# A change to a kernel

A Trainium2 kernel in raw Bass for eight cores. Each change is traced through the code before it is run; then its result is given, and at the end why.

## The inputs

From the reference program:

~~~python
D_MODEL = 1024
BATCH = 2
SEQ = 16384
DEPTH = 4
N_MIXERS = 2
N_A = (DEPTH + 1) // 2
N_B = DEPTH // 2
CONV_WIDTH = 31
CONV_INNER = D_MODEL
POOL_INNER = D_MODEL
POOL_WINDOWS = (2, 4, 8, 16)
POOL_GROUPS = len(POOL_WINDOWS)
POOL_GC = POOL_INNER // POOL_GROUPS
RMS_EPS = 1e-6
LN_EPS = 1e-5
def setup_inputs(seed: int = 0) -> dict:
    key = jax.random.key(seed)
    ks = jax.random.split(key, 16)
    D, EA, EB = D_MODEL, CONV_INNER, POOL_INNER
    nrm = jax.random.normal
    f32 = jnp.float32
    return {
        "x": nrm(ks[0], (BATCH, SEQ, D), f32),
        "norm_g": 1.0 + 0.05 * nrm(ks[1], (DEPTH, D), f32),
        "final_g": 1.0 + 0.05 * nrm(ks[2], (D,), f32),
        "conv_w_in": nrm(ks[3], (N_A, D, 3 * EA), f32) * D ** -0.5,
        "conv_dw": nrm(ks[4], (N_A, CONV_WIDTH, EA), f32) * CONV_WIDTH ** -0.5,
        "conv_dw_b": 0.02 * nrm(ks[5], (N_A, EA), f32),
        "conv_ln_g": 1.0 + 0.05 * nrm(ks[6], (N_A, EA), f32),
        "conv_ln_b": 0.02 * nrm(ks[7], (N_A, EA), f32),
        "conv_w_out": nrm(ks[8], (N_A, EA, D), f32) * EA ** -0.5,
        "pool_w_in": nrm(ks[9], (N_B, D, 2 * EB), f32) * D ** -0.5,
        "pool_w_grp": nrm(ks[10], (N_B, POOL_GROUPS, POOL_GC, POOL_GC), f32) * POOL_GC ** -0.5,
        "pool_b_grp": 0.02 * nrm(ks[11], (N_B, EB), f32),
        "pool_scale": 1.0 + 0.1 * nrm(ks[12], (N_B, EB), f32),
        "pool_w_out": nrm(ks[13], (N_B, EB, D), f32) * EB ** -0.5,
    }
~~~

## The kernel

This version passes the check below. Parts that the changes do not touch are left out, as marked.

~~~python
import numpy as np
import concourse.bass as bass
import concourse.mybir as mybir
from concourse.bass_utils import run_bass_kernel_spmd
from contextlib import ExitStack
F32 = mybir.dt.float32
BF16 = mybir.dt.bfloat16
ALU = mybir.AluOpType
AF = mybir.ActivationFunctionType
NCORES = 8
D = 1024
NQ = 8
SEQ = 16384
TOK_PER_CORE = 4096
HALO = 128
# ... lines 16 to 18 left out
NT = 3
P = 8
S = 176
TT = P * S
S0 = (0, 64, 128)
LEN = (64, 64, 48)
N = (512, 512, 384)
XOFF = (0, 4096, 8192)
# ... lines 27 to 29 left out
HC = 4
# ... lines 31 to 37 stand in the diff
P_BG = 72
# ... lines 39 to 47 left out
def w_fold(j, i):
    return 96 + 10 * j + i
NW = 116
def layer(g):
    return g // NLAY, g % NLAY, (g % NLAY) // 2
def is_conv(g):
    return (g % NLAY) % 2 == 0
def conv_no(g):
    return 2 * (g // NLAY) + (g % NLAY) // 2
RING = []
PLACE = {}
EVICT = {}
EVENTS = {}
def _ring(kind, *key):
    PLACE[(kind,) + key] = len(RING)
# ... lines 63 to 72 stand in the diff
            for c in range(3):
                for qq in range(2):
                    _ring("a", g, qq, c)
                    _ring("b", g, qq, c)
            for qq in range(2, NQ):
# ... lines 78 to 85 stand in the diff
                    _ring("u", g, h, b)
# ... lines 87 to 95 left out
def _piece(key, source, place):
    PIECE[key] = len(PIECES)
    PIECES.append((source, PLACE[place]))
def _make_pieces():
    for g in range(NG):
        j = layer(g)[2]
        if is_conv(g):
# ... lines 103 to 112 stand in the diff
        for e in range(NQ):
            _piece((g, "Z", e), ("w", w_conv(j, 16 + e) if is_conv(g) else w_pool(j, e)), ("z", g, 2, e))
# ... lines 115 to 119 left out
def hn_no(g, c):
    return 8 * (3 * g + c)
def build_program():
    nc = bass.Bass("TRN2", target_bir_lowering=False, dynamic_dma_scratch_size=8192)
    x_d = nc.dram_tensor("x", [128, NT, 8 * TT], F32, kind="ExternalInput").ap()
    w_d = nc.dram_tensor("w", [NW, 128, 1024], F32, kind="ExternalInput").ap()
# ... lines 126 to 136 stand in the diff
            return es.enter_context(nc.sbuf_tensor(name, shape, dt))
        def sem(name):
            return es.enter_context(nc.semaphore(name))
        x_sb = [sb(f"x{c}", [128, NQ, N[c]], F32) for c in range(3)]
        slot = [sb(f"slot{i}", [128, NQ, 512], BF16) for i in range(4)]
        vreg = sb("vreg", [128, 8 * TT], BF16)
        u_sb = [sb(f"u{i}", [128, P, US], BF16) for i in range(2)]
        uph = [sb(f"uph{i}", [128, 8, US], BF16) for i in range(2)]
        vph = [sb(f"vph{i}", [128, 8, S], BF16) for i in range(2)]
        sqph = sb("sqph", [128, 8, S], BF16)
# ... lines 147 to 159 stand in the diff
        prm = sb("prm_sb", [128, NPRM], F32)
        PM = sb("PM", [128, 13, 128], BF16)
        ones = sb("ones", [128, 128], BF16)
        epsr = sb("epsr", [128, 1], F32)
        zero1 = sb("zero1", [128, 1], F32)
        bs = sb("bs", [128, 16], F32)
        ps = [es.enter_context(nc.psum_tensor(f"ps{i}", [128, 512], F32)) for i in range(8)]
        v_ch = vreg[:].rearrange("r (q p s) -> r q p s", q=NQ, p=P)
        uT = vreg[:].rearrange("r (b c) -> r b c", b=NB)
# ... lines 169 to 181 stand in the diff
        d_u = [sem(f"d_u{i}") for i in range(2)]
        d_uph = [sem(f"d_uph{i}") for i in range(2)]
        d_vw = [sem(f"d_vw{i}") for i in range(2)]
        d_v = [sem(f"d_v{i}") for i in range(8)]
        d_band = [sem(f"d_band{i}") for i in range(2)]
        d_prev = [sem(f"d_prev{j}") for j in range(2)]
        d_st = [sem(f"d_st{i}") for i in range(4)]
# ... lines 189 to 193 left out
        def sz(g, c):
# ... lines 195 to 208 stand in the diff
            def free_bank(kind, *key):
                n = PLACE[(kind,) + key]
                if n >= 4:
                    kind, count = RING[n - 4]
                    q.wait_ge(evict_sem[kind], count)
                return ps[n % 4]
            def weights(*key):
                n = PIECE[key]
                q.wait_ge(d_w[n % NS], 16 * (n // NS + 1))
            def wslot(*key):
                return PIECE[key] % NS
# ... lines 220 to 258 left out
            def stat(g, e):
# ... lines 260 to 265 left out
                for gr in range(8):
                    first, end = e == 0 and gr == 0, e == NQ - 1 and gr == 7
                    q.matmul(out=ps[7][:, 0:S], lhsT=PM[:, 12, :], rhs=vph[e % 2][:, gr, :], start=first, stop=end,
                             skip_group_check=True)
# ... lines 270 to 289 stand in the diff
                o, w = free_bank("z", g, c, e), wslot(g, "Z", e)
                for k in range(NQ):
                    mm = q.matmul(out=o[:, 0:N[c]], lhsT=wr[:, w, k * 128:k * 128 + 128], rhs=hn(g, c)[:, k, :],
# ... lines 293 to 307 left out
            def pool(g, c, e):
# ... lines 309 to 319 left out
                for i in range(LEN[c] // 16):
# ... lines 321 to 326 left out
                    if left:
                        lt = uT[:, b - 1, :] if b else prevT[j][:, :]
                        mm = q.matmul(out=o, lhsT=lt[:, e * 128:e * 128 + 128], rhs=PM[:, 4 + e // 2, :],
                                      start=False, stop=True)
                mm.then_inc(m_pool, 1)
            def proj_o(g, c, e):
                if c == 0:
                    weights(g, "O", e)
                o, w = free_bank("o", g, c, e), wslot(g, "O", e)
# ... lines 336 to 342 stand in the diff
                mm.then_inc(m_p, 1)
            q.wait_ge(g_const, 1)
            for g in range(NG):
                t, L, j = layer(g)
                if is_conv(g):
# ... lines 348 to 358 left out
                    for e in range(2, NQ):
                        for c in range(3):
# ... lines 361 to 369 stand in the diff
                            proj_z(g, c, e)
# ... lines 371 to 393 left out
        def scalar_program(q):
            def square_x(t, L, c, e):
                n = rms_no(t, L, c)
                if e == 0 and n:
                    q.wait_ge(m_rms, n)
                if L == 0:
                    if e % 4 == 0:
                        q.wait_ge(d_x[c][e // 4], 16 * (t + 1))
                else:
                    q.wait_ge(v_x, 24 * (4 * t + L - 1) + 8 * c + e + 1)
                q.activation(out=sq[:, e, 0:N[c]], in_=x_sb[c][:, e, :], func=AF.Square).then_inc(a_sq, 1)
# ... lines 405 to 434 stand in the diff
                q.wait_ge(m_stat, n)
                q.activation(out=sqph[:], in_=vph[e % 2][:], func=AF.Square).then_inc(a_vsq, 1)
            def ln_root(g):
                n = conv_no(g)
                q.wait_ge(m_stat, 8 * n + 8)
                q.activation(out=s1[:], in_=ps[7][:, 0:S], func=AF.Square).then_inc(a_mu2, 1)
# ... lines 441 to 454 stand in the diff
                q.activation(out=uT[:, b, h * 512:h * 512 + 512], in_=bank("u", g, h, b)[:, :],
                             func=AF.Copy).then_inc(a_uT, 1)
            q.wait_ge(g_const, 1)
            q.wait_ge(d_prm, 16)
            for g in range(NG):
                t, L, j = layer(g)
                if L == 0:
# ... lines 462 to 465 left out
                    root(t, 0, 0)
# ... lines 467 to 472 stand in the diff
                            if L == 0 and c == 0:
                                root(t, 0, 1 + e)
                                if e == 0:
                                    for k in range(NQ):
                                        square_x(t, 0, 2, k)
# ... lines 478 to 486 stand in the diff
                            silu_z(g, c, e)
                            if c == 0 and e == 0:
                                square_v(g, 6)
                            if c == 0 and e == 1:
# ... lines 491 to 503 stand in the diff
                            copy_u(g, h, b)
# ... lines 505 to 516 left out
        def vector_program(q):
            def norm(g, c, ks=range(NQ)):
                t, L, _ = layer(g)
                n = rms_no(t, L, c)
                for k in ks:
# ... lines 522 to 529 stand in the diff
                n = rms_no(t, 4, c)
                for k in ks:
                    if k == 0:
                        q.wait_ge(a_r, n + 1)
# ... lines 534 to 538 left out
                    q.scalar_tensor_tensor(out=fst[:, k * N[c]:(k + 1) * N[c]], in0=x_sb[c][:, k, :],
                                           scalar=pcol(P_GAIN + 32 + k), in1=rr[n % 2][:, 0:N[c]],
                                           op0=ALU.mult, op1=ALU.mult).then_inc(v_fin, 1)
            def next_norm(t, L, c, ks):
                if L == 3:
                    final(t, c, ks)
# ... lines 545 to 567 stand in the diff
                    q.wait_ge(m_stat, 8 * n + e - 1)
                    q.wait_ge(d_vw[w], 16 * (4 * n + e // 2))
                for h in range(4):
# ... lines 571 to 573 left out
                    q.tensor_tensor(out=vph[w][:, 2 * h:2 * h + 2, :],
# ... lines 575 to 591 stand in the diff
                q.scalar_tensor_tensor(out=s2[:], in0=ps[7][:, S:2 * S], scalar=LN_EPS, in1=s1[:],
                                       op0=ALU.add, op1=ALU.subtract).then_inc(v_var, 1)
                q.wait_ge(a_lnr, n + 1)
# ... lines 595 to 619 stand in the diff
                q.wait_ge(a_sz, EVICT[("z", g, c, e)])
                q.scalar_tensor_tensor(out=sz(g, c)[:, e, :], in0=ps[4 + m % 3][:, 0:N[c]],
                                       scalar=bs[:, j * 8 + e:j * 8 + e + 1], in1=sz(g, c)[:, e, :],
                                       op0=ALU.add, op1=ALU.mult).then_inc(v_pg, 1)
# ... lines 624 to 635 stand in the diff
            q.tensor_tensor(out=bs[:], in0=prm[:, P_BG:P_BG + 16], in1=prm[:, P_SC:P_SC + 16],
                            op=ALU.mult).then_inc(v_bs, 1)
            q.wait_ge(v_bs, 1)
            q.wait_ge(g_const, 1)
            for g in range(NG):
                t, L, j = layer(g)
                if is_conv(g):
# ... lines 643 to 652 left out
                                norm(g, 2)
# ... lines 654 to 674 stand in the diff
                        for e in range(NQ):
# ... lines 676 to 688 left out
        def gpsimd_program(q):
            def load(*key):
                n = PIECE[key]
                (src, i), place = PIECES[n][0], None
                if n >= NS:
                    q.wait_ge(m_p, PIECES[n - NS][1] + 1)
                if src == "w":
                    piece = w_d[i]
                else:
                    j, i = i
                    if key[0] < NLAY:
                        for k in range(4):
                            q.wait_ge(d_st[k], 32 * (j + 1))
                    piece = wps[j, i].rearrange("r k c -> r (k c)")
                q.dma_start(out=wr[:, n % NS, :], in_=piece).then_inc(d_w[n % NS], 16)
            def build(n, e):
                w = e % 2
                if 8 * n + e >= 2:
                    q.wait_ge(m_conv, 4 * (8 * n + e - 1))
                q.wait_ge(d_band[w], 16 * (4 * n + e // 2 + 1))
                q.tensor_tensor(out=cw[w][:].rearrange("r g (c i) -> r g c i", i=P),
                                in0=band[w][:].rearrange("r (g i) -> r g i", i=P).unsqueeze(2)
                                .to_broadcast([128, 8 * NJ, 16, P]),
# ... lines 712 to 798 stand in the diff
                    q.wait_ge(v_fin, 24 * (t - 1) + 8 * c + 4 * i + 4)
                h = 4 * N[c]
                q.dma_start(out=x_sb[c][:, 4 * i:4 * i + 4, :].rearrange("r k n -> r (k n)"),
                            in_=x_d[:, t, XOFF[c] + i * h:XOFF[c] + i * h + h]).then_inc(d_x[c][i], 16)
# ... lines 803 to 810 left out
                q.dma_start(out=band[e % 2][:], in_=band_d[n % 2, e]).then_inc(d_band[e % 2], 16)
# ... lines 812 to 817 stand in the diff
                n, w = conv_no(g), e % 2
                q.wait_ge(d_u[w], 16 * (4 * n + e // 2 + 1))
# ... lines 820 to 826 left out
            def v_in(g, e):
# ... lines 828 to 837 left out
                q.dma_start(out=v_ch[:, e, :, :].rearrange("r p s -> r (p s)"),
                            in_=vd[e].rearrange("g (c p) s -> (g c) (p s)", p=P)).then_inc(d_v[e], 16)
            def ln_rows(g):
# ... lines 841 to 853 stand in the diff
                            in_=stage[:, (8 * j + k) % 4, :, :]).then_inc(d_st[k % 4], 16)
            q.dma_start(out=prm[:], in_=prm_d[:]).then_inc(d_prm, 16)
# ... lines 856 to 858 left out
            load_band(0, 1)
# ... lines 860 to 866 stand in the diff
                    n = conv_no(g)
# ... lines 868 to 875 left out
                    u_in(g, 1)
# ... lines 877 to 888 stand in the diff
                    v_in(g, 7)
# ... lines 890 to 895 stand in the diff
                    q.wait_ge(m_pool, 24 * (n - 1) + 8)
                    q.wait_ge(a_uT, 22 * n)
# ... lines 898 to 928 left out
def _prep_core_inputs(c, x, common):
    b, s0 = c // 4, (c % 4) * TOK_PER_CORE
    xc = np.zeros((NT * TT, D), np.float32)
    start = s0 == 0
    if start:
# ... lines 934 to 943 stand in the diff
    pm = np.zeros((128, 13, 128), np.float32)
    tt = np.arange(128)
    for gi, w in enumerate(WINDOWS):
# ... lines 947 to 951 left out
        for kind, m in ((0, band / w - eye), (1, (dprev < w).astype(np.float32) / w), (2, band / cnt[None, :] - eye)):
# ... lines 953 to 962 left out
def kernel(x, norm_g, final_g, conv_w_in, conv_dw, conv_dw_b, conv_ln_g, conv_ln_b, conv_w_out,
# ... lines 964 to 966 left out
    for l in range(4):
# ... lines 968 to 974 stand in the diff
# ... lines 975 to 980 left out
        for p in range(P):
            for i in range(NJ):
                for p2 in range(P):
# ... lines 984 to 990 stand in the diff
        pout = np.asarray(pool_w_out[j], np.float32)
# ... lines 992 to 1008 left out
    out = np.empty((2, SEQ, D), np.float32)
# ... lines 1010 to 1018 stand in the diff
~~~

## The check

Each version is built for the chip and then run in the instruction-level simulator with its race detector on. The run must end, and the outputs must be finite and agree with the reference within bounds. A version can fail by a data race, a semaphore race, a deadlock, NaN or inf, wrong values, a read of memory that it has not written, or a refusal by the build. The simulator fills memory that was never written with NaN and refuses most reads of bytes that still belong to an earlier tile.

## Change 1, to the kernel above

~~~diff
--- before.py
+++ after.py
@@ -31,7 +31,7 @@
 US = S + HC
 NLAY = 4
 NG = NLAY * NT
-NS = 14
+NS = 16
 P_GAIN = 0
 P_LNG = 40
 P_LNB = 56
@@ -63,10 +63,9 @@
     EVENTS[kind] = EVENTS.get(kind, 0) + 1
     EVICT[(kind,) + key] = EVENTS[kind]
     RING.append((kind, EVENTS[kind]))
-def _fold(j):
-    for k in range(8):
-        for h in range(2):
-            _ring("fold", j, k, h)
+FOLD = {}
+for _i in range(16):
+    FOLD.setdefault((4 + (_i >= 9), (_i // 3 if _i < 9 else (_i - 9) // 3)), []).append((_i // 2, _i % 2))
 def _make_ring():
     for g in range(NG):
         if is_conv(g):
@@ -78,8 +77,9 @@
                 for c in range(3):
                     _ring("a", g, qq, c)
                     _ring("b", g, qq, c)
-                if g == 0 and qq in (3, 5):
-                    _fold((qq - 3) // 2)
+                    if g in (0, 2):
+                        for k, h in FOLD.get((qq, c), ()):
+                            _ring("fold", g // 2, k, h)
         else:
             for h in range(2):
                 for b in range(NB):
@@ -103,10 +103,9 @@
             for qq in range(NQ):
                 for part in range(2):
                     _piece((g, "A", qq, part), ("w", w_conv(j, 2 * qq + part)), ("ab"[part], g, qq, 2))
-                if g == 0 and qq in (3, 5):
-                    f = (qq - 3) // 2
+                if g in (0, 2) and qq == 3:
                     for i in range(10):
-                        _piece((g, "F", f, i), ("w", w_fold(f, i)), ("fold", f, 7, 1))
+                        _piece((g, "F", i), ("w", w_fold(j, i)), ("fold", j, 7, 1))
         else:
             for i in range(8):
                 _piece((g, "U", i), ("p", (j, i)), ("u", g, i // 4, NB - 1))
@@ -126,11 +125,11 @@
     band_d = nc.dram_tensor("band", [2, 8, 128, 8 * NJ * 8], F32, kind="ExternalInput").ap()
     prm_d = nc.dram_tensor("prm", [128, NPRM], F32, kind="ExternalInput").ap()
     pm_d = nc.dram_tensor("pm", [128, 13 * 128], F32, kind="ExternalInput").ap()
-    scr_d = nc.dram_tensor("scr", [128, 2048], F32, kind="ExternalInput").ap()
+    scr_d = nc.dram_tensor("scr", [2, 128, 1024], F32, kind="ExternalInput").ap()
     out_d = nc.dram_tensor("out", [128, NT, 8 * TT], F32, kind="ExternalOutput").ap()
     ud = nc.dram_tensor("ud", [8, 8, 128, US], BF16, kind="Internal").ap()
     vd = nc.dram_tensor("vd", [8, 8, 128, S], BF16, kind="Internal").ap()
-    lnd = nc.dram_tensor("lnd", [2, 8, S], F32, kind="Internal").ap()
+    lnd = nc.dram_tensor("lnd", [2 * TT], F32, kind="Internal").ap()
     wps = nc.dram_tensor("wps", [2, 8, 128, 2, 512], BF16, kind="Internal").ap()
     with ExitStack() as es:
         def sb(name, shape, dt):
@@ -147,13 +146,12 @@
         cw = [sb(f"cw{i}", [128, 8 * NJ, 128], BF16) for i in range(2)]
         wr = sb("wr", [128, NS, 1024], BF16)
         sq = sb("sq", [128, NQ, 512], BF16)
-        tmp = [sb(f"tmp{i}", [128, 512], F32) for i in range(3)]
-        lnl = sb("lnl", [128, 512], F32)
+        tmp = [sb(f"tmp{i}", [128, 2, 512], F32) for i in range(2)]
         rr = [sb(f"rr{i}", [128, 512], F32) for i in range(2)]
         s1 = sb("s1", [128, S], F32)
         s2 = sb("s2", [128, S], F32)
         rst = sb("rst", [128, 2, S], F32)
-        rb = sb("rb", [128, 2 * TT], F32)
+        rb = [sb(f"rb{c}", [128, 2, N[c]], F32) for c in range(3)]
         band = [sb(f"band{i}", [128, 8 * NJ * 8], F32) for i in range(2)]
         hist = [sb(f"hist{j}", [128, NQ, P, HC], BF16) for j in range(2)]
         prevT = [sb(f"prevT{j}", [128, D], BF16) for j in range(2)]
@@ -169,13 +167,15 @@
         fst = vreg[:].bitcast(F32)[:, 0:4096]
         stage = slot[3][:].rearrange("r k n -> r (k n)").rearrange("r (i h c) -> r i h c", i=4, h=2)
         m_rms, m_p, m_conv, m_stat, m_pool = map(sem, ("m_rms", "m_p", "m_conv", "m_stat", "m_pool"))
-        a_sq, a_lg, a_r, a_tanh, a_sz, a_uT, a_vsq, a_mu2, a_lnl, a_lnr, a_y = map(
-            sem, ("a_sq", "a_lg", "a_r", "a_tanh", "a_sz", "a_uT", "a_vsq", "a_mu2", "a_lnl", "a_lnr", "a_y"))
+        a_sq, a_lg, a_r, a_tanh, a_sz, a_uT, a_vsq, a_mu2, a_lnl, a_lnr, a_y, a_hi, a_ho = map(
+            sem, ("a_sq", "a_lg", "a_r", "a_tanh", "a_sz", "a_uT", "a_vsq", "a_mu2", "a_lnl", "a_lnr", "a_y", "a_hi", "a_ho"))
         v_bs, v_hn, v_fin, v_u, v_ph, v_fold, v_var, v_nmr, v_n1, v_n2, v_gate, v_pg, v_add, v_x = map(
             sem, ("v_bs", "v_hn", "v_fin", "v_u", "v_ph", "v_fold", "v_var", "v_nmr", "v_n1", "v_n2", "v_gate", "v_pg",
                   "v_add", "v_x"))
         g_const, g_cw = map(sem, ("g_const", "g_cw"))
-        d_prm, d_pm, d_sc, d_lnw, d_ln = map(sem, ("d_prm", "d_pm", "d_sc", "d_lnw", "d_ln"))
+        d_prm, d_pm, d_sc = map(sem, ("d_prm", "d_pm", "d_sc"))
+        d_lnw = [sem(f"d_lnw{c}") for c in range(3)]
+        d_ln = [sem(f"d_ln{c}") for c in range(3)]
         d_w = [sem(f"d_w{i}") for i in range(NS)]
         d_x = [[sem(f"d_x{c}_{i}") for i in range(2)] for c in range(3)]
         d_o = [sem(f"d_o{c}") for c in range(3)]
@@ -195,14 +195,18 @@
             return slot[(2 * g + c + 3) % 4][:, :, 0:N[c]]
         def ph(ap, c):
             return ap.rearrange("r (p s) -> r p s", p=P)
+        def phases(ap):
+            return ap.rearrange("r (s p) -> r p s", p=P)
         def intime(ap):
-            return ap.rearrange("r (s p) -> r p s", p=P)
-        def across(ap):
             return ap.rearrange("r (p s) -> r s p", p=P)
+        def half(n):
+            return tmp[n // 2 % 2][:, n % 2, :]
         def vv(e, c):
             return v_ch[:, e, :, S0[c]:S0[c] + LEN[c]]
-        def rrow(i, c):
-            return rb[:, i * TT:(i + 1) * TT].rearrange("r (p s) -> r p s", p=P)[:, :, S0[c]:S0[c] + LEN[c]]
+        def vv2(e, c):
+            return v_ch[:, e:e + 2, :, S0[c]:S0[c] + LEN[c]]
+        def row2(i, c):
+            return rb[c][:, i, :].rearrange("r (p s) -> r p s", p=P).unsqueeze(1).to_broadcast([128, 2, P, LEN[c]])
         def bank(kind, *key):
             return ps[PLACE[(kind,) + key] % 4]
         def tensor_program(q):
@@ -270,20 +274,19 @@
                     mm = q.matmul(out=ps[7][:, S:2 * S], lhsT=PM[:, 12, :], rhs=sqph[:, gr, :], start=False, stop=end,
                                   skip_group_check=True)
                 mm.then_inc(m_stat, 1)
-            def fold(j):
-                for i in range(10):
-                    weights(0, "F", j, i)
-                for k in range(8):
-                    for h in range(2):
-                        o = free_bank("fold", j, k, h)
-                        for gi in (2 * h, 2 * h + 1):
-                            for kk in range(2):
-                                mm = q.matmul(out=o[:, (gi % 2) * 256:(gi % 2) * 256 + 256],
-                                              lhsT=wr[:, wslot(0, "F", j, 2 * gi + kk), k * 128:k * 128 + 128],
-                                              rhs=wr[:, wslot(0, "F", j, 8 + gi // 2),
-                                                     (gi % 2) * 512 + kk * 256:(gi % 2) * 512 + kk * 256 + 256],
-                                              start=(kk == 0), stop=(kk == 1))
-                        mm.then_inc(m_p, 1)
+            def fold(j, k, h):
+                if k == 0 and h == 0:
+                    for i in range(10):
+                        weights(2 * j, "F", i)
+                o = free_bank("fold", j, k, h)
+                for gi in (2 * h, 2 * h + 1):
+                    for kk in range(2):
+                        mm = q.matmul(out=o[:, (gi % 2) * 256:(gi % 2) * 256 + 256],
+                                      lhsT=wr[:, wslot(2 * j, "F", 2 * gi + kk), k * 128:k * 128 + 128],
+                                      rhs=wr[:, wslot(2 * j, "F", 8 + gi // 2),
+                                             (gi % 2) * 512 + kk * 256:(gi % 2) * 512 + kk * 256 + 256],
+                                      start=(kk == 0), stop=(kk == 1))
+                mm.then_inc(m_p, 1)
             def proj_z(g, c, e):
                 if c == 0:
                     weights(g, "Z", e)
@@ -336,7 +339,10 @@
                 n = conv_no(g) if is_conv(g) else conv_no(g - 1)
                 for k in range(NQ):
                     if e == 0:
-                        q.wait_ge(v_gate if is_conv(g) else v_pg, 24 * n + 8 * c + k + 1)
+                        if is_conv(g):
+                            q.wait_ge(v_gate, 12 * n + 4 * c + k // 2 + 1)
+                        else:
+                            q.wait_ge(v_pg, 24 * n + 8 * c + k + 1)
                     rhs = vv(k, c) if is_conv(g) else sz(g, c)[:, k, :]
                     mm = q.matmul(out=o[:, 0:N[c]], lhsT=wr[:, w, k * 128:k * 128 + 128], rhs=rhs,
                                   start=(k == 0), stop=(k == NQ - 1))
@@ -361,9 +367,10 @@
                             proj_ab(g, e, c)
                             if c == 1 and e >= 3:
                                 stat(g, e - 3)
+                            if g in (0, 2):
+                                for k, h in FOLD.get((e, c), ()):
+                                    fold(j, k, h)
                         conv(g, e - 2)
-                        if g == 0 and e in (3, 5):
-                            fold((e - 3) // 2)
                     conv(g, 6)
                     for c in range(3):
                         for e in range(NQ):
@@ -405,30 +412,42 @@
             def root(t, L, c):
                 n = rms_no(t, L, c)
                 q.wait_ge(m_rms, n + 1)
-                q.activation(out=lnl[:, 0:N[c]], in_=ps[7][:, 0:N[c]], func=AF.Ln, bias=epsr[:, 0:1],
-                             scale=1.0).then_inc(a_lg, 1)
-                q.wait_ge(a_lg, n + 1)
                 if n >= 2:
                     tt, ll = divmod((n - 2) // 3, 5)
                     if ll == 4:
                         q.wait_ge(v_fin, 24 * tt + 8 * ((n - 2) % 3) + 8)
                     else:
                         q.wait_ge(v_hn, hn_no(4 * tt + ll, (n - 2) % 3) + 8)
-                q.activation(out=rr[n % 2][:, 0:N[c]], in_=lnl[:, 0:N[c]], func=AF.Exp, bias=zero1[:, 0:1],
-                             scale=-0.5).then_inc(a_r, 1)
+                r = rr[n % 2][:, 0:N[c]]
+                q.activation(out=r, in_=ps[7][:, 0:N[c]], func=AF.Ln, bias=epsr[:, 0:1], scale=1.0).then_inc(a_lg, 1)
+                q.wait_ge(a_lg, n + 1)
+                q.activation(out=r, in_=r, func=AF.Exp, bias=zero1[:, 0:1], scale=-0.5).then_inc(a_r, 1)
             def tanh_b(g, e, c):
                 n = EVICT[("b", g, e, c)]
                 q.wait_ge(m_p, PLACE[("b", g, e, c)] + 1)
-                if n > 3:
-                    q.wait_ge(v_u, n - 3)
-                q.activation(out=tmp[n % 3][:, 0:N[c]], in_=bank("b", g, e, c)[:, 0:N[c]], func=AF.Tanh,
+                if n > 4:
+                    q.wait_ge(v_u, n - 4)
+                q.activation(out=ph(half(n)[:, 0:N[c]], c), in_=phases(bank("b", g, e, c)[:, 0:N[c]]), func=AF.Tanh,
                              scale=0.5).then_inc(a_tanh, 1)
+            def history_in(g, e):
+                n, w, j = conv_no(g), e % 2, layer(g)[2]
+                if 4 * n + e // 2:
+                    q.wait_ge(d_u[w], 16 * (4 * n + e // 2))
+                    q.wait_ge(a_ho, max(8 * n + e - 1, 0) if 8 * n + e >= 2 else 0)
+                q.activation(out=u_sb[w][:, :, 0:HC], in_=hist[j][:, e, :, :], func=AF.Copy).then_inc(a_hi, 1)
+            def history_out(g, e):
+                w, j = e % 2, layer(g)[2]
+                q.wait_ge(v_u, EVICT[("a", g, e, 2)])
+                q.activation(out=hist[j][:, e, :, :], in_=u_sb[w][:, :, S:S + HC], func=AF.Copy).then_inc(a_ho, 1)
             def silu_z(g, c, e):
-                if g == 0 and c == 0 and e == 0:
+                if g in (0, 2) and c == 0 and e == 0:
                     for i in range(4):
-                        q.wait_ge(d_st[i], 64)
+                        q.wait_ge(d_st[i], 32 * (g // 2 + 1))
                 q.wait_ge(m_p, PLACE[("z", g, c, e)] + 1)
-                q.activation(out=sz(g, c)[:, e, :], in_=bank("z", g, c, e)[:, 0:N[c]], func=AF.Silu).then_inc(a_sz, 1)
+                o, z = sz(g, c)[:, e, :], bank("z", g, c, e)[:, 0:N[c]]
+                if is_conv(g):
+                    o, z = ph(o, c), phases(z)
+                q.activation(out=o, in_=z, func=AF.Silu).then_inc(a_sz, 1)
             def square_v(g, e):
                 n = 8 * conv_no(g) + e
                 q.wait_ge(v_ph, 4 * n + 4)
@@ -441,14 +460,15 @@
                 q.wait_ge(v_var, n + 1)
                 q.activation(out=s1[:], in_=s2[:], func=AF.Ln, bias=zero1[:, 0:1], scale=1.0).then_inc(a_lnl, 1)
                 q.wait_ge(a_lnl, n + 1)
-                q.wait_ge(d_lnw, 16 * n)
+                for c in range(3):
+                    q.wait_ge(d_lnw[c], 16 * n)
                 q.activation(out=rst[:, 0, :], in_=s1[:], func=AF.Exp, bias=zero1[:, 0:1],
                              scale=-0.5).then_inc(a_lnr, 1)
             def silu_v(g, c, e):
                 j = layer(g)[2]
-                n = 24 * conv_no(g) + 8 * c + e
-                q.wait_ge(v_n2, n + 1)
-                q.activation(out=vv(e, c), in_=ph(tmp[n % 3][:, 0:N[c]], c), func=AF.Silu,
+                m = 12 * conv_no(g) + 4 * c + e // 2
+                q.wait_ge(v_n2, m + 1)
+                q.activation(out=vv(e, c), in_=ph(tmp[m % 2][:, e % 2, 0:N[c]], c), func=AF.Silu,
                              bias=pcol(P_LNB + j * 8 + e), scale=pcol(P_LNG + j * 8 + e)).then_inc(a_y, 1)
             def copy_u(g, h, b):
                 q.wait_ge(m_p, PLACE[("u", g, h, b)] + 1)
@@ -467,6 +487,8 @@
                     for e in range(NQ):
                         square_x(t, 0, 1, e)
                 if is_conv(g):
+                    history_in(g, 0)
+                    history_in(g, 1)
                     for c in range(3):
                         for e in range(2):
                             tanh_b(g, e, c)
@@ -478,9 +500,16 @@
                             elif c == 0 and e == 0:
                                 root(t, L, 2)
                     for e in range(2, NQ):
+                        if e == 2:
+                            history_out(g, 0)
                         for c in range(3):
+                            if c == 1:
+                                history_out(g, e - 1)
+                            if c == 0:
+                                history_in(g, e)
                             tanh_b(g, e, c)
                         square_v(g, e - 2)
+                    history_out(g, 7)
                     ys = [(c, e) for c in range(3) for e in range(NQ)]
                     for c in range(3):
                         for e in range(NQ):
@@ -491,13 +520,16 @@
                                 square_v(g, 7)
                             if c == 0 and e == 3:
                                 ln_root(g)
-                            if 8 * c + e >= 12:
-                                silu_v(g, *ys[8 * c + e - 12])
-                    for i in range(12, 16):
-                        silu_v(g, *ys[i])
-                    for e in range(NQ):
-                        silu_v(g, 2, e)
+                            if 8 * c + e >= 11:
+                                silu_v(g, *ys[8 * c + e - 11])
+                    silu_v(g, 1, 5)
+                    for e in range(0, NQ, 2):
                         square_x(t, L + 1, 0, e)
+                        square_x(t, L + 1, 0, e + 1)
+                        silu_v(g, *ys[14 + e])
+                        silu_v(g, *ys[15 + e])
+                    silu_v(g, 2, 6)
+                    silu_v(g, 2, 7)
                 else:
                     for h in range(2):
                         for b in range(NB):
@@ -522,8 +554,6 @@
                     if k == 0:
                         q.wait_ge(a_r, n + 1)
                     o, xk, r = hn(g, c)[:, k, :], x_sb[c][:, k, :], rr[n % 2][:, 0:N[c]]
-                    if L % 2:
-                        o, xk, r = o.rearrange("r (s p) -> r s p", p=P), across(xk), across(r)
                     q.scalar_tensor_tensor(out=o, in0=xk, scalar=pcol(P_GAIN + L * 8 + k),
                                            in1=r, op0=ALU.mult, op1=ALU.mult).then_inc(v_hn, 1)
             def final(t, c, ks=range(NQ)):
@@ -545,23 +575,15 @@
                 else:
                     norm(4 * t + L + 1, c, ks)
             def make_u(g, e, c):
-                j = layer(g)[2]
-                n, w, m = EVICT[("b", g, e, c)], e % 2, 4 * conv_no(g) + e // 2
-                if c == 0:
-                    if m:
-                        q.wait_ge(d_u[w], 16 * m)
-                    hj = hist[j][:, e, :, :]
-                    q.scalar_tensor_tensor(out=u_sb[w][:, :, 0:HC], in0=hj, scalar=1.0, in1=hj, op0=ALU.mult,
-                                           op1=ALU.max)
+                n, w, m = EVICT[("b", g, e, c)], e % 2, 8 * conv_no(g) + e
+                if c == 0 and m >= 2:
+                    q.wait_ge(d_u[w], 16 * (m // 2))
+                    q.wait_ge(a_ho, m - 1)
                 q.wait_ge(a_tanh, n)
                 q.scalar_tensor_tensor(out=u_sb[w][:, :, HC + S0[c]:HC + S0[c] + LEN[c]],
-                                       in0=ph(tmp[n % 3][:, 0:N[c]], c), scalar=1.0,
-                                       in1=ph(bank("a", g, e, c)[:, 0:N[c]], c), op0=ALU.add,
+                                       in0=ph(half(n)[:, 0:N[c]], c), scalar=1.0,
+                                       in1=phases(bank("a", g, e, c)[:, 0:N[c]]), op0=ALU.add,
                                        op1=ALU.mult).then_inc(v_u, 1)
-                if c == 2:
-                    q.wait_ge(v_u, n)
-                    ue = u_sb[w][:, :, S:S + HC]
-                    q.scalar_tensor_tensor(out=hist[j][:, e, :, :], in0=ue, scalar=1.0, in1=ue, op0=ALU.mult, op1=ALU.max)
             def evict_v(g, e):
                 j, n, w = layer(g)[2], conv_no(g), e % 2
                 if 8 * n + e >= 2:
@@ -575,17 +597,14 @@
                                     in0=ps[4 + m % 3][:, 0:2 * S].rearrange("r (g s) -> r g s", g=2),
                                     in1=prm[:, c0:c0 + 2].unsqueeze(2).to_broadcast([128, 2, S]),
                                     op=ALU.add).then_inc(v_ph, 1)
-            def evict_fold(j):
-                if j == 0:
-                    q.wait_ge(d_sc, 16)
-                for k in range(8):
-                    if 8 * j + k >= 4:
-                        q.wait_ge(d_st[k % 4], 16 * ((8 * j + k) // 4))
-                    for h in range(2):
-                        q.wait_ge(m_p, PLACE[("fold", j, k, h)] + 1)
-                        q.tensor_tensor(out=stage[:, (8 * j + k) % 4, h, :], in0=bank("fold", j, k, h)[:, :],
-                                        in1=rb[:, j * 1024 + h * 512:j * 1024 + h * 512 + 512],
-                                        op=ALU.mult).then_inc(v_fold, 1)
+            def evict_fold(j, k, h):
+                if k == 0 and h == 0:
+                    q.wait_ge(d_sc, 16 * (j + 1))
+                if h == 0 and 8 * j + k >= 4:
+                    q.wait_ge(d_st[k % 4], 16 * ((8 * j + k) // 4))
+                q.wait_ge(m_p, PLACE[("fold", j, k, h)] + 1)
+                q.tensor_tensor(out=stage[:, k % 4, h, :], in0=bank("fold", j, k, h)[:, :],
+                                in1=rb[0][:, h, :], op=ALU.mult).then_inc(v_fold, 1)
             def ln_var(g):
                 n = conv_no(g)
                 q.wait_ge(a_mu2, n + 1)
@@ -595,25 +614,25 @@
                 q.scalar_tensor_tensor(out=rst[:, 1, :], in0=ps[7][:, 0:S], scalar=-1.0, in1=rst[:, 0, :],
                                        op0=ALU.mult, op1=ALU.mult).then_inc(v_nmr, 1)
             def shift(g, c, e):
-                n = 24 * conv_no(g) + 8 * c + e
-                if c == 0 and e == 0:
-                    q.wait_ge(d_ln, 16 * (conv_no(g) + 1))
+                m = 12 * conv_no(g) + 4 * c + e // 2
+                if e == 0:
+                    q.wait_ge(d_ln[c], 16 * (conv_no(g) + 1))
                 if c == 0:
                     q.wait_ge(d_v[e], 16 * (conv_no(g) + 1))
-                if n >= 3:
-                    q.wait_ge(a_y, n - 2)
-                t3 = ph(tmp[n % 3][:, 0:N[c]], c)
-                q.scalar_tensor_tensor(out=t3, in0=vv(e, c), scalar=1.0, in1=rrow(0, c), op0=ALU.mult,
-                                       op1=ALU.mult).then_inc(v_n1, 1)
-                q.wait_ge(v_n1, n + 1)
-                q.scalar_tensor_tensor(out=t3, in0=t3, scalar=1.0, in1=rrow(1, c), op0=ALU.mult,
-                                       op1=ALU.add).then_inc(v_n2, 1)
+                    q.wait_ge(d_v[e + 1], 16 * (conv_no(g) + 1))
+                if m >= 2:
+                    q.wait_ge(a_y, 2 * (m - 1))
+                t4 = tmp[m % 2][:, :, 0:N[c]].rearrange("r e (p s) -> r e p s", p=P)
+                q.tensor_tensor(out=t4, in0=vv2(e, c), in1=row2(0, c), op=ALU.mult).then_inc(v_n1, 1)
+                q.wait_ge(v_n1, m + 1)
+                q.tensor_tensor(out=t4, in0=t4, in1=row2(1, c), op=ALU.add).then_inc(v_n2, 1)
             def gate(g, c, e):
-                n = 24 * conv_no(g) + 8 * c + e
-                q.wait_ge(a_y, n + 1)
-                q.wait_ge(a_sz, EVICT[("z", g, c, e)])
-                q.scalar_tensor_tensor(out=vv(e, c), in0=vv(e, c), scalar=1.0, in1=ph(sz(g, c)[:, e, :], c),
-                                       op0=ALU.mult, op1=ALU.mult).then_inc(v_gate, 1)
+                m = 12 * conv_no(g) + 4 * c + e // 2
+                q.wait_ge(a_y, 2 * m + 2)
+                q.wait_ge(a_sz, EVICT[("z", g, c, e + 1)])
+                q.tensor_tensor(out=vv2(e, c), in0=vv2(e, c),
+                                in1=sz(g, c)[:, e:e + 2, :].rearrange("r e (p s) -> r e p s", p=P),
+                                op=ALU.mult).then_inc(v_gate, 1)
             def pool_gate(g, c, e):
                 j, m = layer(g)[2], 24 * conv_no(g - 1) + 8 * c + e
                 q.wait_ge(m_pool, m + 1)
@@ -624,12 +643,16 @@
             def add(g, c, e):
                 q.wait_ge(m_p, PLACE[("o", g, c, e)] + 1)
                 o = bank("o", g, c, e)[:, 0:N[c]]
-                ins = q.tensor_tensor(out=ph(x_sb[c][:, e, :], c), in0=ph(x_sb[c][:, e, :], c),
-                                      in1=ph(o, c) if is_conv(g) else intime(o), op=ALU.add)
+                xe = x_sb[c][:, e, :]
+                if is_conv(g):
+                    xt = xe.rearrange("r (s p) -> r s p", p=P)
+                    ins = q.tensor_tensor(out=xt, in0=xt, in1=intime(o), op=ALU.add)
+                else:
+                    ins = q.tensor_tensor(out=xe, in0=xe, in1=o, op=ALU.add)
                 if g < NLAY and c == 0:
                     ins.then_inc(v_add, 1)
                     q.wait_ge(v_add, 8 * g + e + 1)
-                    xh = ph(x_sb[0][:, e, :], 0)[:, :, 0:HALO // P]
+                    xh = x_sb[0][:, e, 0:HALO]
                     ins = q.tensor_scalar(out=xh, in0=xh, scalar1=pcol(P_MASK), scalar2=None, op0=ALU.mult)
                 ins.then_inc(v_x, 1)
             q.wait_ge(d_prm, 16)
@@ -654,21 +677,22 @@
                     for e in range(2, NQ):
                         for c in range(3):
                             make_u(g, e, c)
+                            if g in (0, 2):
+                                for k, h in FOLD.get((e, c), ()):
+                                    evict_fold(j, k, h)
                         evict_v(g, e - 2)
-                        if g == 0 and e in (3, 5):
-                            evict_fold((e - 3) // 2)
                     evict_v(g, 6)
                     evict_v(g, 7)
                     ln_var(g)
-                    order = [(c, e) for c in range(3) for e in range(NQ)]
-                    for i, (c, e) in enumerate(order):
+                    units = [(c, e) for c in range(3) for e in range(0, NQ, 2)]
+                    for i, (c, e) in enumerate(units):
+                        if 7 <= i < 11:
+                            add(g, 0, 2 * (i - 7))
+                            add(g, 0, 2 * (i - 7) + 1)
                         shift(g, c, e)
                         if i:
-                            gate(g, *order[i - 1])
-                        if c == 2 and e:
-                            add(g, 0, e - 1)
-                    gate(g, 2, 7)
-                    add(g, 0, 7)
+                            gate(g, *units[i - 1])
+                    gate(g, 2, 6)
                 else:
                     norm(g, 2)
                     for c in range(3):
@@ -712,87 +736,77 @@
                                 in1=prm[:, P_DELTA:P_DELTA + 128].rearrange("r (c i) -> r c i", i=P).unsqueeze(1)
                                 .to_broadcast([128, 8 * NJ, 16, P]),
                                 op=ALU.mult).then_inc(g_cw, 1)
+            def load_ab(g, e):
+                load(g, "A", e, 0)
+                load(g, "A", e, 1)
             for e in range(4):
-                for part in range(2):
-                    load(0, "A", e, part)
+                load_ab(0, e)
             q.memset(ones[:], 1.0 / D)
             q.memset(epsr[:], RMS_EPS)
             q.memset(zero1[:], 0.0)
             for j in range(2):
                 q.memset(hist[j][:], 0.0)
             q.memset(s1[:], 0.0).then_inc(g_const, 1)
-            for i in range(NS - 8):
-                load(0, "F", 0, i)
             q.dma_start(out=PM[:].rearrange("r a b -> r (a b)"), in_=pm_d[:]).then_inc(d_pm, 16)
             q.wait_ge(d_prm, 16)
-            build(0, 0)
-            build(0, 1)
             for g in range(NG):
                 t, L, j = layer(g)
                 more = g + 1 < NG
                 if is_conv(g):
                     n = conv_no(g)
-                    if g == 0:
-                        for i in range(NS - 8, 10):
-                            load(0, "F", 0, i)
-                        for part in range(2):
-                            load(0, "A", 4, part)
+                    if g in (0, 2):
+                        for i in range(8):
+                            load(g, "F", i)
+                        if g == 0:
+                            q.wait_ge(v_hn, 8)
+                            build(0, 0)
+                        load(g, "F", 8)
+                        load(g, "F", 9)
+                        if g == 0:
+                            q.wait_ge(v_hn, 24)
+                            build(0, 1)
+                        load_ab(g, 4)
+                        load_ab(g, 5)
                         build(n, 2)
-                        for part in range(2):
-                            load(0, "A", 5, part)
+                        load_ab(g, 6)
                         build(n, 3)
-                        for i in range(10):
-                            load(0, "F", 1, i)
-                        for part in range(2):
-                            load(0, "A", 6, part)
                         build(n, 4)
-                        for part in range(2):
-                            load(0, "A", 7, part)
+                        load_ab(g, 7)
+                        for e in range(NQ):
+                            load(g, "Z", e)
                         build(n, 5)
-                        for e in range(NQ):
-                            load(0, "Z", e)
-                        for e in range(2):
-                            load(0, "O", e)
-                        for i in range(2):
-                            load(0, "O", 2 + i)
+                        for e in range(4):
+                            load(g, "O", e)
                         build(n, 6)
-                        for i in range(2):
-                            load(0, "O", 4 + i)
+                        load(g, "O", 4)
+                        load(g, "O", 5)
                         build(n, 7)
+                        load(g, "O", 6)
+                        load(g, "O", 7)
                     else:
-                        for e in range(3, NQ):
-                            for part in range(2):
-                                load(g, "A", e, part)
-                        load(g, "Z", 0)
-                        load(g, "Z", 1)
+                        for e in range(4, NQ):
+                            load_ab(g, e)
+                        for e in range(4):
+                            load(g, "Z", e)
                         for e in range(2, NQ):
-                            for i in (2 * e - 2, 2 * e - 1):
+                            for i in (2 * e, 2 * e + 1):
                                 load(g, "ZO"[i // 8], i % 8)
                             build(n, e)
-                    load(g, "O", 6)
-                    load(g, "O", 7)
-                    for i in range(6):
+                    for i in range(8):
                         load(g + 1, "U", i)
-                    for i in range(6, 8):
-                        load(g + 1, "U", i)
-                    for e in range(6):
+                    for e in range(NQ):
                         load(g + 1, "Z", e)
                 else:
                     n = conv_no(g - 1) + 1
                     if more:
+                        q.wait_ge(v_hn, hn_no(g, 2) + 8)
                         build(n, 0)
-                    for e in range(6, 8):
-                        load(g, "Z", e)
-                    for e in range(2):
+                        build(n, 1)
+                    for e in range(NQ):
                         load(g, "O", e)
                     if more:
-                        build(n, 1)
-                    for e in range(2, 8):
-                        load(g, "O", e)
-                    if more:
-                        for e in range(3):
-                            for part in range(2):
-                                load(g + 1, "A", e, part)
+                        for e in range(4):
+                            load_ab(g + 1, e)
         def sync_program(q):
             def load_x(t, c, i):
                 if t:
@@ -812,6 +826,7 @@
             def u_out(g, e):
                 w = e % 2
                 q.wait_ge(v_u, EVICT[("a", g, e, 2)])
+                q.wait_ge(a_hi, 8 * conv_no(g) + e + 1)
                 q.dma_start(out=ud[e].rearrange("g (c p) s -> (g c) (p s)", p=P),
                             in_=u_sb[w][:].rearrange("r p s -> r (p s)")).then_inc(d_u[w], 16)
             def u_in(g, e):
@@ -841,13 +856,21 @@
                 n = conv_no(g)
                 q.wait_ge(v_nmr, n + 1)
                 q.wait_ge(a_lnr, n + 1)
-                q.dma_start(out=lnd.rearrange("i p s -> p i s"), in_=rst[0:8, :, :]).then_inc(d_lnw, 16)
-                q.wait_ge(d_lnw, 16 * (n + 1))
-                if n:
-                    q.wait_ge(v_n2, 24 * n)
-                else:
-                    q.wait_ge(v_fold, 32)
-                q.dma_start(out=rb[:], in_=lnd.rearrange("i p s -> (i p s)").partition_broadcast(128)).then_inc(d_ln, 16)
+                off = [2 * P * S0[c] for c in range(3)]
+                for c in range(3):
+                    q.dma_start(out=lnd[off[c]:off[c] + 2 * N[c]].rearrange("(i p s) -> p i s", i=2, p=P),
+                                in_=rst[0:8, :, S0[c]:S0[c] + LEN[c]]).then_inc(d_lnw[c], 16)
+                q.wait_ge(v_n2, 12 * n)
+                if n < 2:
+                    q.wait_ge(v_fold, 16 * (n + 1))
+                for c in range(3):
+                    q.wait_ge(d_lnw[c], 16 * (n + 1))
+                    q.dma_start(out=rb[c][:].rearrange("r i n -> r (i n)"),
+                                in_=lnd[off[c]:off[c] + 2 * N[c]].partition_broadcast(128)).then_inc(d_ln[c], 16)
+            def scale_rows(j):
+                if j:
+                    q.wait_ge(v_n2, 12)
+                q.dma_start(out=rb[0][:].rearrange("r i n -> r (i n)"), in_=scr_d[j]).then_inc(d_sc, 16)
             def fold_out(j, k):
                 q.wait_ge(v_fold, 2 * (8 * j + k) + 2)
                 q.dma_start(out=wps[j, k // 2::4, :, k % 2, :].rearrange("h r c -> r h c"),
@@ -860,7 +883,7 @@
             for c in range(1, 3):
                 for i in range(2):
                     load_x(0, c, i)
-            q.dma_start(out=rb[:, 0:2048], in_=scr_d[:]).then_inc(d_sc, 16)
+            scale_rows(0)
             for g in range(NG):
                 t, L, j = layer(g)
                 if is_conv(g):
@@ -877,12 +900,12 @@
                     for e in range(2, NQ):
                         load_band(n, e)
                         u_out(g, e)
+                        if g in (0, 2) and e in (4, 5):
+                            for k in range(4 * e - 16, 4 * e - 12):
+                                fold_out(j, k)
                         u_in(g, e)
                         v_out(g, e - 2)
                         v_in(g, e - 2)
-                        if g == 0 and e in (3, 5):
-                            for k in range(8):
-                                fold_out((e - 3) // 2, k)
                     v_out(g, 6)
                     v_in(g, 6)
                     v_out(g, 7)
@@ -890,6 +913,8 @@
                     ln_rows(g)
                 else:
                     n = conv_no(g - 1) + 1
+                    if g == 1:
+                        scale_rows(1)
                     if g + 1 < NG:
                         load_band(n, 0)
                         load_band(n, 1)
@@ -934,10 +959,10 @@
         xc[HALO:] = x[b, 0:TOK_PER_CORE]
     else:
         xc[:] = x[b, s0 - HALO:s0 + TOK_PER_CORE]
-    x6 = xc.reshape(NT, S, P, NQ, 128)
+    x6 = xc.reshape(NT, TT, NQ, 128)
     xl = np.zeros((128, NT, 8 * TT), np.float32)
     for i in range(3):
-        part = x6[:, S0[i]:S0[i] + LEN[i]].transpose(4, 0, 3, 2, 1)
+        part = x6[:, P * S0[i]:P * S0[i] + N[i]].transpose(3, 0, 2, 1)
         xl[:, :, XOFF[i]:XOFF[i] + 8 * N[i]] = part.reshape(128, NT, -1)
     prm = common["prm"].copy()
     prm[:, P_MASK] = 0.0 if start else 1.0
@@ -968,7 +993,7 @@
         prm[:, P_GAIN + l * 8:P_GAIN + l * 8 + 8] = _pq(norm_g[l])
     prm[:, P_GAIN + 32:P_GAIN + 40] = _pq(final_g)
     band = np.zeros((2, 8, 128, 8, NJ, 8), np.float32)
-    scr = np.zeros((128, 2048), np.float32)
+    scr = np.zeros((2, 128, 1024), np.float32)
     w = np.zeros((NW, 128, 1024), np.float32)
     for j in range(2):
         prm[:, P_LNG + j * 8:P_LNG + j * 8 + 8] = _pq(conv_ln_g[j])
@@ -984,7 +1009,7 @@
                     lag = 8 * i + p2 - p
                     if 0 <= lag <= 30:
                         band[j, :, p::P, :, i, p2] = dw[30 - lag].transpose(0, 2, 1)
-        scr[:, j * 1024:j * 1024 + 1024] = np.asarray(pool_scale[j], np.float32)[None, :]
+        scr[j] = np.asarray(pool_scale[j], np.float32)[None, :]
         cin = np.asarray(conv_w_in[j], np.float32)
         cout = np.asarray(conv_w_out[j], np.float32)
         pin = np.asarray(pool_w_in[j], np.float32)
@@ -1010,9 +1035,9 @@
     for c in range(NCORES):
         b, s0 = c // 4, (c % 4) * TOK_PER_CORE
         oc = np.asarray(res.results[c]["out"], np.float32)
-        full = np.empty((NT, S, P, NQ, 128), np.float32)
+        full = np.empty((NT, TT, NQ, 128), np.float32)
         for k in range(3):
-            part = oc[:, :, XOFF[k]:XOFF[k] + 8 * N[k]].reshape(128, NT, NQ, P, LEN[k])
-            full[:, S0[k]:S0[k] + LEN[k]] = part.transpose(1, 4, 3, 2, 0)
+            part = oc[:, :, XOFF[k]:XOFF[k] + 8 * N[k]].reshape(128, NT, NQ, N[k])
+            full[:, P * S0[k]:P * S0[k] + N[k]] = part.transpose(1, 3, 2, 0)
         out[b, s0:s0 + TOK_PER_CORE] = full.reshape(NT * TT, D)[HALO:]
     return out
~~~

### Trace

1. Hunks in order.
- `NS` 14→16: `wr`, `d_w`, slot indices.
- `FOLD` spreads the 16 fold units over (e,c) in g=0 and g=2; ring and pieces follow.
- `scr` becomes [2,128,1024]; `lnd` becomes flat.
- `tmp` becomes two [128,2,512], `lnl` goes, `rb` splits per chunk.
- New `a_hi`, `a_ho`; per-chunk `d_lnw`, `d_ln`.
- View helpers: `phases`, new `intime`, `half`, `vv2`, `row2`.
- TensorE: `fold(j,k,h)`, a new `v_gate` count.
- ScalarE: `root` in place, history copies, permuting `silu_z`, reordered `silu_v`.
- VectorE: paired `shift` and `gate`, single-unit `evict_fold`, `add` layout.
- GpSimd: load/build order. Sync: `a_hi` wait, `ln_rows`, `scale_rows`, `fold_out`.
- Host: x and out in time order.

2. Does SBUF still fit? Bytes per partition: x 45056, slots 32768, vreg 22528, u 5760, uph 5760, vph 5632, sqph 2816. cw: lags to 30 give NJ=5, so 20480. wr 32768, sq 8192, tmp 8192, rr 4096, s1+s2+rst 2816, rb 11264, band 2560, hist 1024, prevT 4096, PM 3328, ones 256, bs 64, two scalars 8. Sum 219464. The lines giving `NPRM` are left out; the visible columns (40+32+32, a bias column per e, group and j =128, mask, 128 delta) suggest 361, 1444 B. Total about 220908. The Trainium skill's SBUF page gives 224 KiB active less descriptor scratch; with `dynamic_dma_scratch_size=8192` that leaves about 221,000. It fits, narrowly, with a little left for rounding.

3. Do piece numbers and load order agree? g=0: A0–A3 are 0–7, F 8–17, A4 18–19, A5 20–21, A6 22–23, A7 24–25, Z 26–33, O 34–41. GpSimd issues exactly that sequence. F8 (16) waits for A0's last use, A5 for A2, A6 for A3, A7 (24) for F0, hence `fold(0,7,1)` at (5,2), and Z7 (33) for F9. No wait points past its consumer: A7 is needed at e=6+1, after the folds. g=2 begins at 66; F0 waits for pool O0, and the rest repeats. g=4: Z4,Z5 wait for A2, O0,O1 for A4, O6,O7 for A7. Pool U0–U7 wait for conv Z0–Z7, pool Z for conv O. Order is consistent per slot.

4. Can a build starve a conv? `build(0,2)` waits `m_conv` 4, conv 0, issued at e=2. `build(n,4)` waits for conv 2, at e=4 after the fold matmuls; conv 4 comes at e=6. `build(n,5)` stands after A7 and Z, which wait for the folds at e=5; conv 5 is at e=7. `build(n,7)` waits for conv 5 and A6, both issued before conv 7. No cycle.

5. The folds. Units 0–8 fall at e=4, three per c; 9–11 at (5,0), 12–14 at (5,1), 15 at (5,2). Ring, TensorE and VectorE all use a/b first, then the folds. Unit 8 is (4,0), waiting `d_st[0]` ≥16, i.e. `fold_out(0)`, which follows `u_out(4)`, which needs `make_u(4,2)`. VectorE issues `make_u(4,2)` before unit 8, so it is released. `fold_out(3)` needs `v_fold` 8, units 0–7, all before it. For j=1, k=0 waits 32 and k=4 waits 48; the final count 64 matches `32 * (g // 2 + 1)` in `silu_z`. Stage is slot 3. At g=2 its last reader is `proj_o(1,2,·)`, whose `m_p` the vector adds awaited.

6. `rb[0]` is reused for scale rows and LN rows. `scale_rows(1)` waits `v_n2` 12, all of g=0's shifts. `ln_rows` n=0 waits `v_fold` 16, n=1 waits 12 and 32, later ones 12n. Each write follows the last read. For `lnd`, offsets 0, 1024, 2048 with sizes 1024, 1024, 768 sum to 2816 = 2·TT. Its rewrite waits `v_nmr` n+1, which VectorE issues after observing all of the previous `d_ln`. The write source [8,2,LEN] matches `p i s`.

7. History copies. `history_in(g,2)` waits `d_u[0]` ≥16(4n+1) and `a_ho` ≥8n+1; `history_out(0)` directly precedes it. e=3 needs `a_ho` 8n+2, from `history_out(1)` at e=2,c=1. e=7 needs 8n+6, supplied at e=6,c=1. `make_u` at c=0 waits `a_ho` m−1, the same e−2 copy, issued by then. Does the DMA see columns 0:HC? `q.wait_ge(a_hi, 8 * conv_no(g) + e + 1)` closes it. `hist` starts from the memset behind `g_const`. Columns 176–179 come from chunk 2 (132–180), covered by the `v_u` wait.

8. `tmp`. `half(n)`: n=1→[0][1], 2→[1][0], 3→[1][1], 4→[0][0], 5→[0][1]; period four, and `v_u` n−4 matches. Shift m reuses `tmp[m%2]` after `a_y` ≥2(m−1), which is both silus of unit m−2. Before a layer's first tanh, ScalarE has observed every `v_n2`, so shift writes are behind it; shift's first write follows VectorE's own tanh waits.

9. Could the paired LN section lock up? Silu 0 sits at z index 11, silu 12 at 23, then 13. VectorE i=7: add 0,1 need c=0 gates, units 0–3, done by i=4; the z banks before `o` are freed by ScalarE's z loop, which needs only units 0–6. Then shift 7 and gate 6, waiting for silu 12,13. ScalarE squares 0,1, then silu 14,15. i=8: gate 7 waits for silu 15, behind squares 0,1, whose adds are done. i=10: gate 9 waits for silu 18,19 behind squares 4,5, added at i=9. i=11: gate 10 waits for silu 20,21 behind squares 6,7, added at i=10. Silu 22,23 and gate 11 end it. `proj_o` waits 12n+4c+k//2+1, the right unit.

10. `root` now waits for norm n−2 before Ln. Does that hold ps[7] too long? The same engine blocked there before its Exp already, and norm n−2 needs `a_r` n−1, issued earlier. `rr` is protected from the overwrite, and `a_lg` separates Ln from Exp.

11. Layout. Chunk tokens are `(s p)`. `phases` turns a, b and z into phase order; `uph`, v, `sz` and `rb` stay phase-major; `intime(o)` returns (s,p) for the add against `xe` as (s,p). Pool layers stay in time order throughout. The mask covers 0:128, the same 16×8 tokens. The host transposes (3,0,2,1) and (1,3,2,0) are inverse.

12. Operand legality: `vv2`, `row2` and `t4` have three free dimensions, as does `build`'s broadcast `tensor_tensor`. Both inputs start at partition 0, so the VectorE page's different-quadrant hang does not apply. GpSimd touches no PSUM.

13. Forecast: no fault was found. The thinnest margin is SBUF space, resting on an unseen `NPRM`; the riskiest new access is the ScalarE history write into `u_sb`, closed by the `a_hi` wait in `u_out`. The version is expected to pass.

Verdict before the run: it passes the check (chance of passing: 80 in 100).

### Result

The version passed the check. It also gave the right result on a Trainium2 chip.

## Why change 1 passed

A near version deadlocked:

~~~text
DeadlockException: Deadlock detected!
simulate(): machine quiescent with 5 timeline(s) still parked — deadlock:
  Core 0: PE waits for DVE, DVE waits for SP, SP waits for PE.
  Core 0: PE is stuck at I-591 (EventSemaphore, just before kernel.py:259): v_ph (Sem122) is 8 and must be >= 9. DVE I-17838 (TensorTensor, kernel.py:596) would add 1, but comes 6 instructions after I-17832, where DVE is stuck; 183 more instructions would add to it.
[cut]
~~~

From that version to this one:

~~~diff
--- before.py
+++ after.py
@@ -901,10 +901,10 @@
                         load_band(n, e)
                         u_out(g, e)
+                        if g in (0, 2) and e in (4, 5):
+                            for k in range(4 * e - 16, 4 * e - 12):
+                                fold_out(j, k)
                         u_in(g, e)
                         v_out(g, e - 2)
                         v_in(g, e - 2)
-                        if g in (0, 2) and e in (4, 5):
-                            for k in range(4 * e - 16, 4 * e - 12):
-                                fold_out(j, k)
                     v_out(g, 6)
                     v_in(g, 6)
~~~

The delicate place is the SP order at e=4. VectorE's unit 8 (k=4, h=0) reuses stage 0. `evict_fold` therefore waits `d_st[0]` ≥ 16, and only `fold_out(0)` supplies that. `evict_v(2)` stands behind unit 8 on VectorE.

In the near version the `fold_out` loop came after `u_in`, `v_out` and `v_in`. Its message has PE waiting for `v_ph` ≥ 9 with 8 done, so `evict_v(0)` and `evict_v(1)` were finished and the first add of `evict_v(2)` was missing. That add stood 6 instructions past where DVE was stuck, and DVE waited for SP. This fits unit 8's `d_st` wait.

PE's need is likely conv 2's last group. m=11 takes the same bank of `ps[4 + m % 3]` as m=8. SP waiting for PE is likely `u_in(4)`, which refills the `uph` buffer that conv 2 reads; those lines are left out. A wait in `v_out(2)` on its data would have pointed at DVE instead.

The moved loop breaks the ring. At e=4 it needs `v_fold` 2 to 8, units 0–7, all issued before unit 8. At e=5 units 10, 12 and 14 wait on stages already sent at e=4. The rule, that a queue cannot reach an instruction behind its own blocked wait, comes from the code and the message.

The trace in hindsight. Step 5 decided it: `fold_out(0)` follows `u_out(4)`, and `make_u(4,2)` precedes unit 8. It does not name the danger that the near version shows, `u_in(4)` standing ahead of `fold_out`, nor SP's earlier items; step 4's "No cycle" covers only builds and loads. Step 2's total rests on a guessed `NPRM` (and an inferred NJ); the result settles only that the build accepts the space, not the margin. Step 13 ranked the ScalarE history write into `u_sb`, closed by the `a_hi` wait, as the riskiest new access, while the near version's fault lay in the `fold_out` order. The chip run gave the right result too.

To carry over. When work is spread over a loop and a reused staging slot waits for a DMA, check on the issuing queue that this DMA stands before any wait that depends, through other engines, on the stalled consumer's later instructions.
